# A change to a kernel

A Trainium2 kernel in raw Bass. Each change is traced through the code before it is run; then its result is given, and at the end why.

## The inputs

From the reference program:

~~~python
D_MODEL = 1024
BATCH = 1
SEQ = 512
DEPTH = 1
CHUNK = 64
QBLOCK = 128
A_HEADS = 8
A_HEAD_DIM = 64
A_WIDTH = A_HEADS * A_HEAD_DIM
KV_RANK = 128
IDX_HEADS = 8
IDX_DIM = 64
IDX_TOPK_MAX = 256
IDX_W_SCALE = (IDX_HEADS ** -0.5) * (IDX_DIM ** -0.5)
ATTN_SCALE = A_HEAD_DIM ** -0.5
NUM_BUCKETS = 32
MAX_DISTANCE = 128
B_HEADS = 4
B_KEY_DIM = 128
B_VAL_DIM = 128
B_WIDTH = B_HEADS * B_VAL_DIM
B_FDIM = B_HEADS * B_KEY_DIM
COL_AQ = A_WIDTH
COL_CKV = KV_RANK
COL_IQ = IDX_HEADS * IDX_DIM
COL_IK = IDX_DIM
COL_IW = IDX_HEADS
COL_HQ = B_FDIM
COL_HF = B_FDIM
COL_HI = B_WIDTH
COL_HG = B_WIDTH
IN_WIDTH = COL_AQ + COL_CKV + COL_IQ + COL_IK + COL_IW + COL_HQ + COL_HF + COL_HI + COL_HG
N_EXPERTS = 64
TOP_K = 8
N_GROUPS = 8
TOPK_GROUPS = 4
EXPERT_DIM = 256
SHARED_DIM = 256
ROUTED_SCALE = 2.5
MOE_BLOCK = 512
DEEPNORM_ALPHA = (2 * DEPTH) ** 0.25
DEEPNORM_BETA = (8 * DEPTH) ** -0.25
kernel_name = "hybrid_dsa_hgrn2_moe_deepnorm_adaln"
def setup_inputs(seed: int = 0) -> dict:
    key = jax.random.key(seed)
    ks = jax.random.split(key, 26)
    L, D = DEPTH, D_MODEL
    nrm = jax.random.normal
    f32 = jnp.float32
    return {
        "x": nrm(ks[0], (BATCH, SEQ, D), f32),
        "c": nrm(ks[1], (BATCH, D), f32),
        "w_ada": nrm(ks[2], (L, D, 6 * D), f32) * (0.1 * D ** -0.5),
        "b_ada": nrm(ks[3], (L, 6 * D), f32) * 0.02,
        "w_in": nrm(ks[4], (L, D, IN_WIDTH), f32) * D ** -0.5,
        "kv_norm_g": 1.0 + 0.02 * nrm(ks[5], (L, KV_RANK), f32),
        "w_uk": nrm(ks[6], (L, A_HEADS, A_HEAD_DIM, KV_RANK), f32) * KV_RANK ** -0.5,
        "w_uv": nrm(ks[7], (L, A_HEADS, KV_RANK, A_HEAD_DIM), f32) * (DEEPNORM_BETA * KV_RANK ** -0.5),
        "rel_bias": nrm(ks[8], (NUM_BUCKETS, A_HEADS), f32) * 0.5,
        "hgrn_lb": nrm(ks[9], (L, B_FDIM), f32),
        "gnorm_g": 1.0 + 0.02 * nrm(ks[10], (L, B_VAL_DIM), f32),
        "w_out": nrm(ks[11], (L, D, D), f32) * (DEEPNORM_BETA * D ** -0.5),
        "ln1_g": 1.0 + 0.02 * nrm(ks[12], (L, D), f32),
        "ln1_b": 0.02 * nrm(ks[13], (L, D), f32),
        "w_router": nrm(ks[14], (L, D, N_EXPERTS), f32) * D ** -0.5,
        "router_bias": 0.01 * nrm(ks[15], (L, N_EXPERTS), f32),
        "w_gate": nrm(ks[16], (L, N_EXPERTS, D, EXPERT_DIM), f32) * D ** -0.5,
        "w_up": nrm(ks[17], (L, N_EXPERTS, D, EXPERT_DIM), f32) * D ** -0.5,
        "w_down": nrm(ks[18], (L, N_EXPERTS, EXPERT_DIM, D), f32) * (DEEPNORM_BETA * EXPERT_DIM ** -0.5),
        "ws_gate": nrm(ks[19], (L, D, SHARED_DIM), f32) * D ** -0.5,
        "ws_up": nrm(ks[20], (L, D, SHARED_DIM), f32) * D ** -0.5,
        "ws_down": nrm(ks[21], (L, SHARED_DIM, D), f32) * (DEEPNORM_BETA * SHARED_DIM ** -0.5),
        "ln2_g": 1.0 + 0.02 * nrm(ks[22], (L, D), f32),
        "ln2_b": 0.02 * nrm(ks[23], (L, D), f32),
    }
def setup_inputs(seed=0):
    import zlib
    import numpy as np
    out = dict(_drawn_inputs(seed))
    spreads = {}
    factors = {'kv_norm_g': 5.013, 'gnorm_g': 2.901, 'ln2_g': 2.823, 'ln2_b': 2.909}
    for name, (base, spread) in spreads.items():
        noise = np.random.default_rng([zlib.crc32(name.encode()), seed]).standard_normal(out[name].shape)
        drawn = base * np.exp(spread * noise) if base else spread * noise
        out[name] = __import__('jax').numpy.asarray(drawn.astype(out[name].dtype))
    for name, factor in factors.items():
        out[name] = (out[name] * factor).astype(out[name].dtype)
    return out
~~~

## The kernel

This version passes the check below. Parts that the changes do not touch are left out, as marked.

~~~python
from contextlib import ExitStack
import concourse.bass as bass
import numpy as np
from concourse import mybir
F32 = mybir.dt.float32
BF16 = mybir.dt.bfloat16
F32R = mybir.dt.float32r
I32 = mybir.dt.int32
ALU = mybir.AluOpType
ACT = mybir.ActivationFunctionType
AX_X = mybir.AxisListType.X
P = 128
T, D = 512, 1024
NT = T // P
KD = D // P
# ... lines 16 to 18 left out
NE, ED, NG, TG, EK = 64, 256, 8, 4, 8
KF = ED // P
# ... lines 21 to 24 left out
NEG = -1.0e30
FILL = -3.0e38
TAKEN = -3.4e38
RING = 4
W = 512
NBIAS = 640
# ... lines 31 to 36 stand in the diff
    out = [(s // (2 * m) == t // (2 * m)) & (s % (2 * m) < m) & (t % (2 * m) >= m) for m in LEVELS]
    return np.stack(out + [s == t], 1).astype(np.uint8).reshape(P, -1)
def bucket_onehot():
    starts = [8, 12, 16, 23, 32, 46, 64, 91]
    out = np.zeros((32, NBIAS), np.float32)
    for m in range(NBIAS):
# ... lines 43 to 51 left out
def build(nc, x, c, w_ada, b_ada, w_in, kv_norm_g, w_uk, w_uv, rel_bias, hgrn_lb, gnorm_g, w_out,
          ln1_g, ln1_b, w_router, router_bias, w_gate, w_up, w_down, ws_gate, ws_up, ws_down,
          ln2_g, ln2_b, out):
# ... lines 55 to 65 left out
    u2_d = nc.dram_tensor("u2_rows", (T, D), F32).ap()
    y_d = nc.dram_tensor("expert_rows", (T * EK + P, D), F32).ap()
    with ExitStack() as ctx:
        def sb(name, shape, dt=F32, at=ctx):
            return at.enter_context(nc.sbuf_tensor(name, shape, dt))
        def sem(name):
            return ctx.enter_context(nc.semaphore(name))
        ps = [ctx.enter_context(nc.psum_tensor(f"ps{i}", [P, 512], F32)) for i in range(8)]
# ... lines 74 to 77 left out
        onesb = sb("onesb", [P, P], BF16)
        trib = sb("trib", [P, P], BF16)
        slot_row = sb("slot_row", [P, P])
        tok = sb("tok", [P, NT, 2], BF16)
        fk = sb("fk", [P, 2, HB * T])
        with ExitStack() as over:
# ... lines 84 to 89 stand in the diff
        stat = sb("stat", [P, 64])
        kT, qT = fk[:, 0, :], fk[:, 1, :]
        x1 = fk[:].rearrange("p a (b d) -> p (a b) d", d=D)
        mods = vg[:].rearrange("p t a n -> p (t a n)").rearrange("p (m d) -> p m d", d=D)
        lnrow = aqT[:].rearrange("p a t -> p (a t)").rearrange("p (m d) -> p m d", d=D)
        trunk = ctx.enter_context(ExitStack())
# ... lines 96 to 99 left out
        big1 = sb("big1", [P, 4, 1024], at=trunk)
# ... lines 101 to 121 left out
        vg4, fk4, ring1, ring2, ring3 = [a.rearrange("p j n -> p (j n)").rearrange("p (j n) -> p j n", n=D)
# ... lines 123 to 133 left out
        ke_tok = uT[:, 0:4, :]
        state = ya
        q_lat = uT
        biasT = big2[:].rearrange("p a (b n) -> p (a b) n", n=512)
        PT = big1[:].rearrange("p a (h n) -> p a h n", n=P)
        yaT = iqT
# ... lines 140 to 153 stand in the diff
        sel1 = sb("sel1", [P, 2, NT, P], BF16)
        gates = sb("gates", [P, NT, NE])
        akey = sb("akey", [P, NT, NE])
        posr = sb("posr", [P, NT, MAXPASS * NE + 8])
        idx = sb("idx", [P, 4], I32)
        low = sb("low", [P, 2])
# ... lines 160 to 162 left out
        rt = sb("rt", [P, 6, NT * NE])
        grp = sb("grp", [P, NT * 8 * 12])
        maskb = sb("maskb", [P, NT, NE], BF16)
        nit = sb("nit", [1, 2], I32)
        SHARED = 1
        u2T = wx[:].rearrange("p u a n -> p (u a n)")[:, RING * KD * W:(RING + 1) * KD * W].rearrange("p (b n) -> p b n", n=T)
# ... lines 169 to 237 left out
        ln_loaded = sem("ln_loaded")
# ... lines 239 to 241 left out
        x1_ready = sem("x1_ready")
# ... lines 243 to 245 left out
        v_seq = sem("v_seq")
        a_seq = sem("a_seq")
        p_seq = sem("p_seq")
        class Steps:
            def __init__(self, eng, own):
                self.eng, self.own, self.n = eng, own, 0
# ... lines 252 to 254 left out
            def wait(self):
                self.eng.wait_ge(self.own, self.n)
        units = [("ada", [(0, 0, 4)]), ("ada", [(0, 4, 8)]), ("ada", [(D, 0, 4)]), ("ada", [(D, 4, 6), (D, 6, 8)])]
# ... lines 258 to 262 left out
        for n, (kind, parts) in enumerate(units):
            filled[n % RING] += 16 * (1 if kind == "ada" else len(parts))
            full_at.append(filled[n % RING])
# ... lines 266 to 270 left out
        def unit_full(eng, n):
            eng.wait_ge(ring_full[n % RING], full_at[n])
        def unit_free(eng, n):
            if units[n][0] == "ada":
                eng.wait_ge(ada_used, used_before[n][0])
            else:
                eng.wait_ge(z_done, used_before[n][1])
# ... lines 278 to 283 left out
        def normalise(dve, step, r, dst, t):
# ... lines 285 to 295 left out
            step(dve.tensor_scalar(r, r, stat[:, 16:17], stat[:, 34:35], ALU.subtract, ALU.mult))
            step.wait()
        NB = UNROLL * 6
# ... lines 299 to 306 left out
        route_ready = sem("route_ready")
        tri8_ready = sem("tri8_ready")
        gu_done = sem("gu_done")
        silu_ready = sem("silu_ready")
        h_ready = sem("h_ready")
# ... lines 312 to 316 left out
        y2_done = sem("y2_done")
# ... lines 318 to 324 left out
        low_ready = sem("low_ready")
        idx_ready = sem("idx_ready")
        xg_zero = sem("xg_zero")
        gathered = [sem(f"gathered{i}") for i in range(2)]
        xt2_done = sem("xt2_done")
# ... lines 330 to 335 stand in the diff
        yg_summed = sem("yg_summed")
        diag_ready = sem("diag_ready")
        tile_taken = sem("tile_taken")
        scale_ready = sem("scale_ready")
        normed = sem("normed")
        row_out = sem("row_out")
        last_out = sem("last_out")
        out_stored = sem("out_stored")
        tri8 = sb("tri8", [P, 64])
        cnt = sb("cnt", [P, MAXPASS, NE])
        base = sb("base", [P, MAXPASS, NE])
# ... lines 347 to 353 stand in the diff
        wu_v = w_up[0].rearrange("e (p j) n -> e p (j n)", j=KD)
        wd_v = w_down[0].rearrange("e (p j) n -> e p (j n)", j=KF)
        VIRT = NT
        def slot_weights(s):
# ... lines 358 to 369 stand in the diff
                j = KD if src.shape[0] == D else KF
                sp.dma_start(dst, src.rearrange("(p j) n -> p (j n)", j=j)).then_inc(shared_loaded, 16)
            def load(s, e, parts=range(3)):
# ... lines 373 to 379 stand in the diff
                    load(0, 0)
# ... lines 381 to 388 stand in the diff
            for b_ in range(2):
                sp.wait_ge(gathered[b_], 16)
            load(1, 1, (0, 1))
            load(2, 2, (2,))
            load(3, 3, (0,))
            sp.wait_ge(y2_done, VIRT)
            load(1, 1, (2,))
            n_steps = steps(sp)
# ... lines 397 to 401 left out
            def first_row(col):
                return sp.value_load(base_i[0:1, bass.ds(col, 1)], min_val=0, max_val=T * EK)
            n16 = sp.snap(n_steps * 16)
            with sp.Fori(0, n_steps - UNROLL, UNROLL) as i:
                i16 = sp.snap(i * 16)
                for u in range(UNROLL):
                    done = sp.snap(i + (VIRT + u + 1))
                    stored = sp.snap(i16 + (u + 4) * 16)
                    row = first_row(i + u)
                    e = sp.snap((i + (UNROLL + u)) % NE)
                    sp.wait_ge(gu_done, done)
                    load(u, e, (0, 1))
                    sp.wait_ge(y2_done, done)
                    load(u, e, (2,))
                    store(u, row, done, stored)
            for u in range(UNROLL):
                done = sp.snap(n_steps + (VIRT + u + 1 - UNROLL))
                row = first_row(n_steps + (u - UNROLL))
# ... lines 420 to 425 stand in the diff
                else:
                    sp.wait_ge(last_out, 1)
                sp.dma_start(out_t[:, t, :], x1[:, t, :]).then_inc(out_stored, 16)
            sp.wait_ge(out_stored, 16 * NT)
        def pool_tail(pool):
# ... lines 431 to 438 left out
            pool.memset(posr[:, :, MAXPASS * NE:], -1.0e6).then_inc(xg_zero, 1)
# ... lines 440 to 451 left out
            n_steps = steps(pool)
            last, zero = pool.alloc_register("last_row"), pool.alloc_register("row_zero")
            pool.reg_mov(zero, 0)
            def expert(i, u):
                pool.wait_ge(idx_ready, i + (u + 3))
                pool.reg_add(last, zero, T - 1)
                gather((u + 2) % 4, u % 2, last)
            for u in range(UNROLL):
                expert(0, u)
                pool.wait_ge(y2_left, VIRT)
                pool.wait_ge(y2_right, VIRT)
# ... lines 463 to 465 left out
                pool.tensor_tensor(acc[:, u, :], acc[:, u, :], x1[:, u, :], ALU.add).then_inc(sum_ready, 1)
            with pool.Fori(UNROLL, n_steps, UNROLL) as i:
                for u in range(UNROLL):
                    expert(i, u)
            pool.wait_ge(y_stored, 16 * n_steps + 64)
# ... lines 471 to 477 stand in the diff
                    t, k = (m - NB) // EK, (m - NB) % EK
                    if k < ON_DVE:
                        pool.wait_ge(yg_added, t + 1)
                    else:
                        pool.wait_ge(yg_summed, ON_PE * t + (k - ON_DVE) // 2 * 2 + 2)
                pool.indirect_dma_start(out=yg[:, m % NB, :], out_offset=None, in_=y_d[0:T * EK, :],
                                        in_offset=bass.IndirectOffsetOnAxis(ap=slot8i[:, m:m + 1], axis=0),
                                        bounds_check=last, oob_is_err=False).then_inc(yg_loaded[m % NB // 2], 16)
# ... lines 486 to 491 stand in the diff
                act.wait_ge(gu_done, n + 1)
                if not isinstance(n, int) or n >= 2:
                    act.wait_ge(ht_done, n - 1)
                act.activation(hs[:, u % 2, :], ps[u % 2][:, 0:ED], ACT.Silu).then_inc(silu_ready, 1)
            def turned(n, u):
                act.wait_ge(ht_done, n + 1)
                if not isinstance(n, int) or n >= 2:
                    act.wait_ge(y2_done, n - 1)
                act.activation(hT_hi[:, u % 2, :, :], ps[4][:, 0:ED].rearrange("p (j n) -> p j n", n=P),
                               ACT.Copy).then_inc(ht_ready, 1)
            def shared_out(t):
                act.wait_ge(y2_done, t + 1)
                act.wait_ge(u2_stored[0], 32)
                act.wait_ge(u2_stored[1], 32)
                act.activation(acc[:, t, 0:512], ps[6][:], ACT.Copy).then_inc(y2_left, 1)
                act.activation(acc[:, t, 512:1024], ps[7][:], ACT.Copy).then_inc(y2_right, 1)
            silu_gate(0, 0)
            silu_gate(1, 1)
            turned(0, 0)
# ... lines 511 to 540 stand in the diff
                        act.wait_ge(yg_summed, d - DIAGS + 1)
                    g = t * EK + ON_DVE + d % ON_PE
                    act.activation(diag[:, d % DIAGS, :], ident[:], ACT.Copy, scale=gate8[:, g:g + 1]).then_inc(diag_ready, 1)
            act.wait_ge(gu_done, n_steps + VIRT)
            act.wait_ge(xt2_dve, n_steps + 1)
            act.wait_ge(xt2_act, n_steps + 1)
# ... lines 547 to 557 left out
                                   bias=stat[:, 16 * t + 13:16 * t + 14]).then_inc(normed, 1)
        def pe_tail(pe, turn_u2, router):
            def gate_up(n, u, s, lhs):
                if not isinstance(n, int) or n >= 2:
                    pe.wait_ge(h_ready, n - 1)
                for k, w in enumerate(slot_weights(s)[0:2]):
# ... lines 564 to 569 stand in the diff
                if not isinstance(n, int) or n >= 1:
                    pe.wait_ge(ht_lo_ready, n)
                for j in range(KF):
                    mm = pe.transpose(ps[4][:, j * P:(j + 1) * P], hs[:, u % 2, j::KF], ident[:])
                mm.then_inc(ht_done, 1)
            def down(n, u, s, weights):
                pe.wait_ge(ht_lo_ready, n + 1)
                pe.wait_ge(wd_ready, weights)
                if not isinstance(n, int) or n >= 1:
                    pe.wait_ge(y2_left, n)
                    pe.wait_ge(y2_right, n)
                hi, lo = (w[:].rearrange("p (j n) -> p j n", j=KF) for w in (wd_hi, wd_lo[s]))
                passes = [(a, w, j) for j in range(KF) for a, w in ((hT_hi, hi), (hT_hi, lo), (hT_lo, hi))]
                for half in range(2):
                    for k, (a, w, j) in enumerate(passes):
                        mm = pe.matmul(ps[6 + half][:], a[:, u % 2, j, :], w[:, j, half * 512:half * 512 + 512],
                                       start=(k == 0), stop=(k == len(passes) - 1))
                mm.then_inc(y2_done, 1)
            def places():
                pe.wait_ge(mask_ready, 1)
                for t in range(NT):
                    for q in range(t):
                        pe.matmul(ps[2][:, t * NE:(t + 1) * NE], onesb[:], maskb[:, q, :], start=(q == 0), stop=False)
                    pe.matmul(ps[2][:, t * NE:(t + 1) * NE], trib[:], maskb[:, t, :], start=(t == 0), stop=True)
                for t in range(NT):
                    mm = pe.matmul(ps[3][:, 0:NE], onesb[:], maskb[:, t, :], start=(t == 0), stop=(t == NT - 1))
                mm.then_inc(pos_done, 1)
            def tokens_of(n, k):
                pe.wait_ge(hot_ready, n + 1)
                if not isinstance(n, int) or n >= 1:
# ... lines 600 to 603 left out
            def turn_rows(buf):
# ... lines 605 to 607 left out
                mm.then_inc(xt2_done, 1)
            def shared_gate_up(t, first=0, last=2 * KD):
                if first == 0 and t >= 2:
                    pe.wait_ge(h_ready, t - 1)
                for m in range(first, last):
                    k, j = m // KD, m % KD
                    mm = pe.matmul(ps[t % 2][:, k * ED:(k + 1) * ED], u2T[:, j, t * P:(t + 1) * P],
                                   slot_weights(SHARED)[k][:, j, :], start=(j == 0), stop=(j == KD - 1))
                if last == 2 * KD:
                    mm.then_inc(gu_done, 1)
# ... lines 618 to 633 left out
            turn_h(2, 2)
            down(2, 2, SHARED, 1)
            pe.wait_ge(gathered[0], 16)
            turn_rows(0)
            turn_h(3, 3)
            down(3, 3, SHARED, 1)
# ... lines 640 to 649 stand in the diff
                    down(i + (VIRT + u - 1), u - 1, (u - 1) % UNROLL, i + (u + 1))
                turn_h(i + (VIRT + u), u)
            for u in range(UNROLL):
                expert(0, u)
            with pe.Fori(UNROLL, n_steps, UNROLL) as i:
                for u in range(UNROLL):
                    expert(i, u)
            down(n_steps + (VIRT - 1), UNROLL - 1, UNROLL - 1, n_steps + 1)
            pe.wait_ge(xt2_act, n_steps + 1)
            pe.wait_ge(xt2_dve, n_steps + 1)
            for t in range(NT):
                if t >= 2:
                    pe.wait_ge(tile_taken, t - 1)
                for k in range(ON_DVE, EK):
# ... lines 664 to 666 left out
                    for half in range(2):
                        mm = pe.matmul(ps[2 * (t % 2) + half][:], diag[:, d % DIAGS, :],
                                       yg[:, m % NB, half * 512:half * 512 + 512], start=(k == ON_DVE), stop=(k == EK - 1))
                    mm.then_inc(yg_summed, 1)
        def dve_tail(dve, step):
# ... lines 672 to 674 left out
                step(ins)
                step.wait()
            def gate_times_up(n, u):
                dve.wait_ge(silu_ready, n + 1)
                dve.tensor_tensor(hs[:, u % 2, :], hs[:, u % 2, :], ps[u % 2][:, ED:2 * ED], ALU.mult).then_inc(h_ready, 1)
            def weights_low(s, n):
# ... lines 681 to 686 stand in the diff
                                  hT_hi[:, u % 2, :, :].bitcast(F32), ALU.subtract).then_inc(ht_lo_ready, 1)
            weights_low(SHARED, 1)
            dve.wait_ge(rout_exp, 1)
            dve.wait_ge(tri8_ready, 2)
            seq(dve.tensor_scalar(sc, sc, 1.0, None, ALU.add))
            seq(dve.reciprocal(sc, sc))
            seq(dve.tensor_tensor(sel.rearrange("p (t e) -> p t e", e=NE), sc.rearrange("p (t e) -> p t e", e=NE),
                                  rbias[:].unsqueeze(1).broadcast_to([P, NT, NE]), ALU.add))
            for g in range(G):
                step(dve.max(grp[:, 8 * g:8 * g + 8], sel[:, 8 * g:8 * g + 8]))
            step.wait()
            seq(dve.tensor_tensor(gs[:, 0:G], grp[:, 0:8 * G:8], grp[:, 1:8 * G:8], ALU.add))
            gate_times_up(0, 0)
            g4 = gs[:, 0:G].rearrange("p (t g) -> p t g", g=NG)
            other = g4.unsqueeze(2).broadcast_to([P, NT, NG, NG])
            this = g4.unsqueeze(3).broadcast_to([P, NT, NG, NG])
# ... lines 703 to 705 left out
            seq(dve.tensor_tensor(tmp2.rearrange("p (t n) -> p t n", n=NG * NG), tmp2.rearrange("p (t n) -> p t n", n=NG * NG),
                                  tri8[:].unsqueeze(1).broadcast_to([P, NT, NG * NG]), ALU.mult))
            seq(dve.tensor_tensor(tmp, tmp, tmp2, ALU.add))
            seq(dve.tensor_reduce(gs[:, G:2 * G], tmp.rearrange("p (g h) -> p g h", h=NG), AX_X, ALU.add))
            seq(dve.tensor_scalar(gs[:, 2 * G:3 * G], gs[:, G:2 * G], float(TG), None, ALU.is_lt))
            seq(dve.tensor_scalar(gs[:, 3 * G:4 * G], gs[:, 2 * G:3 * G], -1.0, -FILL, ALU.add, ALU.mult))
            grouped = lambda a: a.rearrange("p (g e) -> p g e", e=8)
            seq(dve.tensor_tensor(grouped(sel), grouped(sel), gs[:, 2 * G:3 * G].unsqueeze(2).broadcast_to([P, G, 8]), ALU.mult))
            seq(dve.tensor_tensor(grouped(sel), grouped(sel), gs[:, 3 * G:4 * G].unsqueeze(2).broadcast_to([P, G, 8]), ALU.add))
            for t in range(NT):
                step(dve.max(grp[:, 8 * t:8 * t + 8], sel[:, t * NE:(t + 1) * NE]))
            step.wait()
            for t in range(NT):
                step(dve.match_replace(sel[:, t * NE:(t + 1) * NE], grp[:, 8 * t:8 * t + 8], sel[:, t * NE:(t + 1) * NE], TAKEN))
# ... lines 720 to 722 left out
            turned_low(0, 0)
# ... lines 724 to 726 left out
            e_rows = lambda a: a.unsqueeze(1).broadcast_to([P, NT, NE])
            by_e = lambda a: a.rearrange("p (t e) -> p t e", e=NE)
            SHIFT = 1.0e6
            def shifted_places():
                dve.wait_ge(pos_done, 1)
                dve.wait_ge(xg_zero, 3)
                seq(dve.scalar_tensor_tensor(out=tmp2, in0=m_, scalar=SHIFT, in1=ps[2][:, 0:NT * NE], op0=ALU.mult, op1=ALU.add))
                seq(dve.tensor_scalar(posr[:, :, 0:NE], by_e(tmp2), -SHIFT, None, ALU.add))
            def counts():
                for r in range(MAXPASS):
                    step(dve.tensor_scalar(cnt[:, r, :], ps[3][:, 0:NE], float(-P * r), 0.0, ALU.add, ALU.max))
                seq(dve.tensor_reduce(grp[0:1, 40:41], ps[3][0:1, 0:NE], AX_X, ALU.max))
            def passes():
                for r in range(1, MAXPASS):
                    step(dve.tensor_scalar(posr[:, :, r * NE:(r + 1) * NE], by_e(tmp2), -SHIFT - P * r, None, ALU.add))
                seq(dve.tensor_scalar(cnt[:], cnt[:], float(P), None, ALU.min))
                seq(dve.tensor_copy(grow[:], ones[:, 0:1].broadcast_to([P, MAXPASS * NE])))
                seq(dve.tensor_tensor_scan(flat(base), grow[:], flat(cnt), 0.0, ALU.mult, ALU.add))
                seq(dve.tensor_tensor(flat(base), flat(base), flat(cnt), ALU.subtract))
                seq(dve.tensor_copy(base_i[:], base[0:1].rearrange("p r e -> p (r e)")))
                seq(dve.tensor_scalar(grp[0:1, 41:42], grp[0:1, 40:41], float(P), None, ALU.is_gt))
# ... lines 748 to 754 stand in the diff
                seq(dve.reciprocal(grp[:, 36:40], grp[:, 32:36]))
                seq(dve.scalar_tensor_tensor(out=gates[:], in0=gates[:], scalar=ROUTED_SCALE,
                                             in1=grp[:, 36:40].unsqueeze(2).broadcast_to([P, NT, NE]), op0=ALU.mult, op1=ALU.mult))
            def slot_keys():
                seq(dve.scalar_tensor_tensor(out=by_e(tmp), in0=by_e(tmp2), scalar=1.0 - SHIFT, in1=e_rows(base[:, 0, :]),
                                             op0=ALU.add, op1=ALU.add))
                for r in range(1, MAXPASS):
                    seq(dve.tensor_tensor(cnt[:, 0, :], base[:, r, :], base[:, r - 1, :], ALU.subtract))
                    seq(dve.tensor_scalar(cnt[:, 0, :], cnt[:, 0, :], float(-P), None, ALU.add))
# ... lines 764 to 767 left out
            def output_slots(tiles):
                for t in tiles:
                    seq(dve.max(slot8[:, t, :], akey[:, t, :]))
                    seq(dve.tensor_scalar(slot8i[:, t * EK:(t + 1) * EK], slot8[:, t, :], -1.0, None, ALU.add))
                    hit = rt[:, 4:6, :].rearrange("p a n -> p (a n)").rearrange("p (k e) -> p k e", e=NE)
                    seq(dve.tensor_tensor(hit, akey[:, t, :].unsqueeze(1).broadcast_to([P, EK, NE]),
                                          slot8[:, t, :].unsqueeze(2).broadcast_to([P, EK, NE]), ALU.is_equal))
                    seq(dve.tensor_tensor(hit, hit, gates[:, t, :].unsqueeze(1).broadcast_to([P, EK, NE]), ALU.mult))
                    seq(dve.tensor_reduce(gate8[:, t * EK:(t + 1) * EK], hit, AX_X, ALU.add))
            def one_hots(n, col, k):
                if not isinstance(n, int) or n >= 2:
                    dve.wait_ge(idx_done, n - 1)
                dve.tensor_tensor(sel1[:, k % 2, :, :], slot_row[:].unsqueeze(1).broadcast_to([P, NT, P]),
                                  col.broadcast_to([P, NT, P]), ALU.is_equal).then_inc(hot_ready, 1)
            def indices(n, k):
                dve.wait_ge(idx_done, n + 1)
                dve.tensor_scalar(low[:, k % 2:k % 2 + 1], ps[5][:, 1:2], float(OOB), None, ALU.add).then_inc(low_ready, 1)
# ... lines 785 to 788 left out
            one_hots(1, posr[:, :, 1:2], 1)
            counts()
            indices(0, 0)
            turned_low(1, 1)
            indices(1, 1)
# ... lines 794 to 805 stand in the diff
                dve.wait_ge(y2_done, i + (VIRT + u + 1))
# ... lines 807 to 830 stand in the diff
                dve.wait_ge(r_std, NT + t + 1)
                seq(dve.reciprocal(st[:, 14:15], st[:, 15:16]))
                dve.scalar_tensor_tensor(out=st[:, 13:14], in0=st[:, 12:13], scalar=-1.0, in1=st[:, 14:15],
                                         op0=ALU.mult, op1=ALU.mult).then_inc(scale_ready, 1)
            dve.wait_ge(sum_ready, NT)
            dve.wait_ge(ln_loaded, 64)
            for t in range(NT):
# ... lines 838 to 859 left out
                if t >= 1:
                    dve.wait_ge(normed, t)
                    seq(dve.tensor_tensor(acc[:, t - 1, :], acc[:, t - 1, :], lnrow[:, 0, :], ALU.mult))
                    dve.tensor_tensor(x1[:, t - 1, :], acc[:, t - 1, :], lnrow[:, 1, :], ALU.add).then_inc(row_out, 1)
# ... lines 864 to 866 left out
            seq(dve.tensor_tensor(r, r, lnrow[:, 0, :], ALU.mult))
            dve.tensor_tensor(x1[:, NT - 1, :], r, lnrow[:, 1, :], ALU.add).then_inc(last_out, 1)
        block = ctx.enter_context(nc.Block())
        @block.sync
        def _(sp):
            def load_unit(n):
# ... lines 873 to 875 left out
                if kind == "ada":
                    slot = ring[:, n % RING, :, :].rearrange("p j n -> p (j n)").rearrange("p (j n) -> p j n", n=D)
                    for k, (col, j0, j1) in enumerate(parts):
                        sp.dma_start(slot[:, j0 % 4:j0 % 4 + j1 - j0, :], ada_v[:, j0:j1, col:col + D])\
# ... lines 880 to 884 left out
            def load_rows(k):
                sp.dma_start(row_buf[k], ada_v[:, 4 * (k % 2):4 * (k % 2) + 4, (2 + k // 2) * D:(3 + k // 2) * D])\
# ... lines 887 to 912 left out
            sp.dma_start(vbias_d, vb.unsqueeze(1).broadcast_to([HA, P, NBIAS])).then_inc(vb_stored, 16)
# ... lines 914 to 948 left out
        def _(act):
# ... lines 950 to 957 left out
            small_load(bcol[:], b_ada[0, 0:2 * D].rearrange("(m p j) -> p m j", m=2, j=KD))
            act.wait_ge(ring_full[1], 16)
            small_load(kvg[:], kv_norm_g[0:1, :].broadcast_to([P, R]))
            small_load(gng[:], gnorm_g[0:1, :].broadcast_to([P, DK]))
# ... lines 962 to 965 left out
            small_load(rbias[:], router_bias[0:1, :].broadcast_to([P, NE]))
# ... lines 967 to 974 left out
            def evac(dst, func=ACT.Identity, src=None, scale=1.0):
                n = zc[0]
                act.wait_ge(z_done, n + 1)
                act.activation(dst, ps[n % 4][:] if src is None else src(ps[n % 4]), func, scale=scale).then_inc(z_evac, 1)
# ... lines 979 to 982 left out
            for t in range(NT):
                act.wait_ge(z_done, zc[0] + 1)
                act.activation(iw[:, t, :], ps[zc[0] % 4][:, 0:8], ACT.Copy, scale=IDX_SCALE)
# ... lines 986 to 996 left out
            act.activation(vb[:, 0:512], ps[5][0:HA, :], ACT.Copy)
            act.activation(vb[:, 512:NBIAS], ps[6][0:HA, 0:128], ACT.Copy).then_inc(vb_ready, 1)
# ... lines 999 to 1024 left out
            for n, dst in enumerate(rest):
# ... lines 1026 to 1031 left out
                if n == 2:
                    act.wait_ge(ct_done, 1)
                    act.activation(cT[:], ps[4][:], ACT.Copy).then_inc(ct_ready, 1)
# ... lines 1035 to 1037 left out
            for c_ in range(NT - 1):
                act.wait_ge(ket_done, c_ + 1)
                act.activation(ke_tok[:, c_, :], ps[c_][:], ACT.Copy).then_inc(ket_ready, 1)
# ... lines 1041 to 1047 left out
            def latent_query(i):
# ... lines 1049 to 1052 left out
                act.activation(q_lat[:, h, :], ps[2 + i % 2][:], ACT.Copy, scale=ATTN_SCALE).then_inc(ql_ready, 1)
            def features(c_):
# ... lines 1055 to 1057 left out
                act.activation(ybT[:, :, c_ * P:(c_ + 1) * P], ps[c_ % 2][:].rearrange("p (h n) -> p h n", n=P),
                               ACT.Copy).then_inc(ybt_ready, 1)
# ... lines 1060 to 1073 left out
            for m in range(3):
                act.dma_start(mods[:, m, :], mods_d[2 * m:2 * m + 2, :].rearrange("u n -> (u n)").unsqueeze(0).broadcast_to([P, D]))\
                    .then_inc(mods_loaded, 16)
            act.dma_start(mods[:, 3, :], b_ada[0:1, 5 * D:6 * D].broadcast_to([P, D])).then_inc(mods_loaded, 16)
# ... lines 1078 to 1080 left out
            act.dma_start(lnrow[:, 0, :], ln1_g[0:1, :].broadcast_to([P, D])).then_inc(ln_loaded, 16)
            act.dma_start(lnrow[:, 1, :], ln1_b[0:1, :].broadcast_to([P, D])).then_inc(ln_loaded, 16)
            for s in range(NSTEP):
# ... lines 1084 to 1093 left out
                if 0 <= s - 1 < NT * HA:
# ... lines 1095 to 1099 left out
                    act.activation(PT[:, 0:b + 1, h, :],
                                   ps[2 + n % 2][:, 0:P * (b + 1)].rearrange("p (k n) -> p k n", n=P),
                                   ACT.Copy).then_inc(pt_ready, 1)
                if s >= 2 and (s - 2) % 4 == 3 and s - 2 < NT * HA:
# ... lines 1104 to 1107 left out
                    act.activation(oT[:, g % 2, :], ps[4 + g % 2][:], ACT.Copy).then_inc(ot_ready, 1)
                if s >= 4 and (s - 4) % 8 == 7 and s - 4 < NT * HA:
                    b = (s - 4) // 8
                    act.wait_ge(yat_done, b + 1)
                    act.activation(yaT[:, :, b * P:(b + 1) * P], ps[7][:].rearrange("p (k n) -> p k n", n=P),
                                   ACT.Copy).then_inc(yat_ready, 1)
            for t in range(NT + 1):
# ... lines 1115 to 1117 left out
                if t >= 1:
                    for k in range(2):
                        act.wait_ge(u2t_done, 2 * t + k - 1)
                        act.activation(u2T[:, 4 * k:4 * k + 4, (t - 1) * P:t * P],
                                       ps[4 + k][:].rearrange("p (j n) -> p j n", n=P), ACT.Copy).then_inc(u2t_ready, 1)
            act.wait_ge(shared_loaded, 48)
            act.wait_ge(u2_ready, NT)
            act.activation(wd_hi[:], flat_weights(SHARED)[2], ACT.Copy).then_inc(wd_hi_ready, 1)
            act_tail(act)
        @block.tensor
        def _(pe):
# ... lines 1129 to 1152 left out
            def feature_tile(unit, col):
                bank = z_bank()
                for j in range(KD):
                    if unit == Z0 and col == 0:
                        pe.wait_ge(ut_ready, j + 1)
                    mm = pe.matmul(bank[:], ring[:, unit % RING, j, col:col + P], uT[:, j, :],
                                   start=(j == 0), stop=(j == KD - 1))
                mm.then_inc(z_done, 1)
            def token_tile(unit, t, col, w):
                bank = z_bank()
                for j in range(KD):
                    mm = pe.matmul(bank[:, 0:w], uT[:, j, t * P:(t + 1) * P], ring[:, unit % RING, j, col:col + w],
# ... lines 1165 to 1351 left out
            def router(t):
# ... lines 1353 to 1355 left out
                for j in range(KD):
                    mm = pe.matmul(ps[6][:, t * NE:(t + 1) * NE], u2T[:, j, t * P:(t + 1) * P], wr[:, j, :],
# ... lines 1358 to 1377 left out
        def _(dve):
            step = Steps(dve, v_seq)
            def ada_terms(w, j0, dst, used, late=False):
                for j in range(j0, j0 + 4):
# ... lines 1382 to 1387 left out
                    if j == j0 + 3:
                        ins.then_inc(used, 1)
# ... lines 1390 to 1417 left out
            for n in range(4):
# ... lines 1419 to 1421 left out
                ada_terms(ring[:, n, :, :].rearrange("p j n -> p (j n)").rearrange("p (j n) -> p j n", n=D), 4 * (n % 2),
# ... lines 1423 to 1476 left out
            dve.scalar_tensor_tensor(out=ke, in0=kT, scalar=0.0, in1=qe, op0=ALU.min,
                                     op1=ALU.subtract).then_inc(lf_dve, 1)
# ... lines 1479 to 1487 left out
            def merge(L):
                li = len(LEVELS) if L == 0 else L - 1
                for h in range(HB):
                    dve.wait_ge(att_done, 4 * L + h + 1)
                    dve.copy_predicated(at_[:, h * 512:(h + 1) * 512].rearrange("p (c n) -> p c n", n=P),
                                        lmask[:, li, :].unsqueeze(1).broadcast_to([P, NT, P]),
                                        ps[4 + h][:].rearrange("p (c n) -> p c n", n=P)).then_inc(att_used, 1)
            for l, m in enumerate(LEVELS):
# ... lines 1496 to 1498 left out
                dve.tensor_tensor(dec.rearrange("p (n w) -> p n w", w=2 * m), bv,
                                  bv[:, :, m - 1:m].broadcast_to([P, HB * T // (2 * m), 2 * m]),
                                  ALU.subtract).then_inc(dif_ready, 1)
# ... lines 1502 to 1519 left out
            dve.tensor_tensor(dec.rearrange("p (n w) -> p n w", w=P), bv, bv[:, :, P - 1:P].broadcast_to([P, 16, P]),
                              ALU.subtract).then_inc(dif_ready, 1)
# ... lines 1522 to 1524 left out
            for t in range(NT):
                v = vg[:, t, 1, :].rearrange("p (h n) -> p h n", n=DK)
                step(dve.tensor_tensor(v, v, gng[:].unsqueeze(1).broadcast_to([P, HB, DK]), ALU.mult))
# ... lines 1528 to 1542 left out
            for c_ in range(NT):
# ... lines 1544 to 1554 left out
                step(dve.tensor_tensor(adaacc[:, 0, :].rearrange("p (h n) -> p h n", n=DK),
                                       ps[4 + c_ % 2][:].rearrange("p (h n) -> p h n", n=DK),
                                       small[:, 28:32].unsqueeze(2).broadcast_to([P, HB, DK]), ALU.mult))
# ... lines 1558 to 1563 left out
            for s in range(NSTEP):
# ... lines 1565 to 1574 left out
                if s >= 3 and (s - 3) % 8 == 7 and s - 3 < NT * HA:
# ... lines 1576 to 1582 left out
                    dve.tensor_tensor(ya[:].rearrange("p (h e) -> p h e", e=DA),
                                      ps[6][:].rearrange("p (h e) -> p h e", e=DA),
                                      small[:, 96 + 8 * b:104 + 8 * b].unsqueeze(2).broadcast_to([P, HA, DA]),
# ... lines 1586 to 1588 left out
            dve.wait_ge(ln_loaded, 32)
            step(dve.tensor_tensor(r1[:, 0, :], lnrow[:, 1, :], mods[:, 2, :], ALU.mult))
            step.wait()
            step(dve.tensor_tensor(mods[:, 1, :], mods[:, 1, :], r1[:, 0, :], ALU.add))
            step(dve.tensor_tensor(mods[:, 2, :], mods[:, 2, :], lnrow[:, 0, :], ALU.mult))
            step.wait()
            for t in range(NT):
# ... lines 1596 to 1617 left out
                step(dve.tensor_tensor(r, r, lnrow[:, 0, :], ALU.mult))
                step.wait()
                dve.tensor_tensor(x1[:, t, :], r, lnrow[:, 1, :], ALU.add).then_inc(x1_ready, 1)
                dve.wait_ge(x1_ready, t + 1)
            dve_tail(dve, step)
def kernel(**inputs):
# ... lines 1624 to 1627 left out
    names = ["x", "c", "w_ada", "b_ada", "w_in", "kv_norm_g", "w_uk", "w_uv", "rel_bias", "hgrn_lb", "gnorm_g", "w_out",
             "ln1_g", "ln1_b", "w_router", "router_bias", "w_gate", "w_up", "w_down", "ws_gate", "ws_up", "ws_down",
             "ln2_g", "ln2_b"]
    arrays, args = {}, []
    for name in names:
        a = _np.ascontiguousarray(inputs[name])
        arrays[f"in_{name}"] = a
        args.append(nc.dram_tensor(f"in_{name}", a.shape, mybir.dt.from_np(a.dtype), kind="ExternalInput").ap())
    out = nc.dram_tensor("out_0", (1, T, D), F32, kind="ExternalOutput").ap()
# ... lines 1637 to 1640 left out
~~~

## The check

Each version is built for the chip and then run in the instruction-level simulator with its race detector on. The run must end, and the outputs must be finite and agree with the reference within bounds. A version can fail by a data race, a semaphore race, a deadlock, NaN or inf, wrong values, a read of memory that it has not written, or a refusal by the build. The simulator fills memory that was never written with NaN and refuses most reads of bytes that still belong to an earlier tile.

## Change 1, to the kernel above

~~~diff
--- before.py
+++ after.py
@@ -31,6 +31,7 @@
 LEVELS = [64, 32, 16, 8, 4, 2, 1]
 MAXPASS = NT
 UNROLL = 4
+J3 = 4
 OOB = 4096
 def level_masks():
     s, t = np.arange(P)[:, None], np.arange(P)[None, :]
@@ -84,6 +85,8 @@
             wd_hi = sb("wd_hi", [P, KF * D], F32R, at=over)
             hT_lo = sb("hT_lo", [P, 2, KF, P], F32R, at=over)
         vg = sb("vg", [P, NT, 2, 512])
+        with ExitStack() as over:
+            gu_hi = sb("gu_hi", [P, 2, J3, ED], F32R, at=over)
         aqT = sb("aqT", [P, 4, T])
         rbias = sb("rbias", [P, NE])
         wr = sb("wr", [P, KD, NE])
@@ -140,14 +143,18 @@
         r1, u2 = big1[:, 0:2, :], big1[:, 2:4, :]
         trunk.close()
         with ExitStack() as over:
-            wd_lo = []
+            gu_lo, wd_lo = [], []
             for s in range(UNROLL):
-                sb(f"over_gate_up{s}", [P, 4 * D], at=over)
+                gu_lo.append(sb(f"gu_lo{s}", [P, 2, KD, ED], F32R, at=over))
                 wd_lo.append(sb(f"wd_lo{s}", [P, KF * D], F32R, at=over))
         wx = sb("wx", [P, UNROLL, 6, D])
         acc = sb("acc", [P, NT, D])
         xg = sb("xg", [P, 2, D])
-        xT = sb("xT", [P, 2, KD, P])
+        with ExitStack() as over:
+            xT_hi = sb("xT_hi", [P, J3, P], F32R, at=over)
+            xT_lo = sb("xT_lo", [P, J3, P], F32R, at=over)
+        xT = sb("xT", [P, 2 * J3 + KD - J3, P])
+        xT_raw = xT[:, 2 * J3:, :]
         yb_ = sb("yrow", [P, 2, D])
         hs = sb("hs", [P, 2, ED])
         hT_hi = sb("hT_hi", [P, 2, KF, P], F32R)
@@ -330,6 +337,11 @@
         xt2_act = sem("xt2_act")
         xt2_dve = sem("xt2_dve")
         w_full = [sem(f"w_full{i}") for i in range(UNROLL)]
+        gu_full = [sem(f"gu_full{i}") for i in range(UNROLL)]
+        hi_used = sem("hi_used")
+        xt_raw_ready = sem("xt_raw_ready")
+        gu_hi_ready = sem("gu_hi_ready")
+        gu_lo_ready = sem("gu_lo_ready")
         y_stored = sem("y_stored")
         yg_loaded = [sem(f"yg_loaded{i}") for i in range(NB // 2)]
         yg_added = sem("yg_added")
@@ -347,7 +359,7 @@
         grow = sb("grow", [P, MAXPASS * NE])
         base_i = sb("base_i", [1, MAXPASS * NE], I32)
         yg = wx[:].rearrange("p a b d -> p (a b) d")
-        diag = xT[:].rearrange("p a j n -> p (a j) n")
+        diag = xT
         def pair_loaded(eng, m):
             eng.wait_ge(yg_loaded[m % NB // 2], 32 * (m // NB + 1))
         wg_v = w_gate[0].rearrange("e (p j) n -> e p (j n)", j=KD)
@@ -358,12 +370,15 @@
             w = wx[:, s, :, :].rearrange("p a n -> p (a n)")
             return (w[:, 0:2048].rearrange("p (j n) -> p j n", j=KD), w[:, 2048:4096].rearrange("p (j n) -> p j n", j=KD),
                     w[:, 4096:6144].rearrange("p (j n) -> p j n", j=KF))
+        def gate_up_weights(s):
+            return wx[:, s, 0:4, :].rearrange("p a n -> p (a n)").rearrange("p (k j n) -> p k j n", k=2, j=KD)
         def flat_weights(s):
             w = wx[:, s, :, :].rearrange("p a n -> p (a n)")
             return w[:, 0:2048], w[:, 2048:4096], w[:, 4096:6144]
         def steps(eng):
             eng.wait_ge(route_ready, 1)
-            return eng.value_load(nit[0:1, 0:1], min_val=NE, max_val=MAXPASS * NE)
+            more = eng.value_load(nit[0:1, 0:1], min_val=0, max_val=(MAXPASS - 1) * NE)
+            return eng.snap(more + NE)
         def sync_tail(sp):
             sp.wait_ge(rows_used, ROWS)
             for dst, src in zip(flat_weights(SHARED), (ws_gate[0], ws_up[0], ws_down[0])):
@@ -373,7 +388,7 @@
                 for k in parts:
                     dst, src = flat_weights(s)[k], (wg_v, wu_v, wd_v)[k]
                     sp.dma_start(dst, src[e] if isinstance(e, int) else src[bass.ds(e, 1)].rearrange("o p n -> (o p) n"))\
-                        .then_inc(w_full[s], 16)
+                        .then_inc(w_full[s] if k == 2 else gu_full[s], 16)
             for t in range(NT):
                 if t == NT - 1:
                     sp.wait_ge(wo_done, NT)
@@ -381,8 +396,6 @@
                 sp.wait_ge(u2_ready, t + 1)
                 sp.dma_start(u2_d[t * P:(t + 1) * P, :], u2[:, t % 2, :]).then_inc(u2_stored[t % 2], 16)
             sp.wait_ge(x1_ready, NT)
-            sp.dma_start(lnrow[:, 0, :], ln2_g[0:1, :].broadcast_to([P, D])).then_inc(ln_loaded, 16)
-            sp.dma_start(lnrow[:, 1, :], ln2_b[0:1, :].broadcast_to([P, D])).then_inc(ln_loaded, 16)
             load(2, 2, (0, 1))
             load(3, 3, (1, 2))
             sp.wait_ge(gu_done, VIRT)
@@ -420,6 +433,8 @@
                 stored = n16 + u * 16
                 done = sp.snap(sp.to_reg(done), min_val=1, max_val=1024)
                 store(u, row, done, stored)
+            sp.dma_start(lnrow[:, 0, :], ln2_g[0:1, :].broadcast_to([P, D])).then_inc(ln_loaded, 16)
+            sp.dma_start(lnrow[:, 1, :], ln2_b[0:1, :].broadcast_to([P, D])).then_inc(ln_loaded, 16)
             for t in range(NT):
                 if t < NT - 1:
                     sp.wait_ge(row_out, t + 1)
@@ -471,7 +486,8 @@
             for b_ in range(2):
                 pool.wait_ge(gathered[b_], 8 * n_steps + 16)
             for s in range(UNROLL):
-                pool.wait_ge(w_full[s], 12 * n_steps)
+                pool.wait_ge(w_full[s], 4 * n_steps)
+                pool.wait_ge(gu_full[s], 8 * n_steps)
             pool.reg_add(last, zero, T * EK - 1)
             for m in range(NT * EK):
                 if m >= NB:
@@ -486,6 +502,14 @@
         def act_tail(act):
             def weights_high(s):
                 act.activation(wd_hi[:], flat_weights(s)[2], ACT.Copy).then_inc(wd_hi_ready, 1)
+            def gate_up_high(s, loaded, used):
+                act.wait_ge(gu_full[s], loaded)
+                if used is not None:
+                    act.wait_ge(hi_used, used)
+                act.activation(gu_hi[:], gate_up_weights(s)[:, :, 0:J3, :], ACT.Copy).then_inc(gu_hi_ready, 1)
+            def rows_high(n):
+                act.wait_ge(xt2_done, n + 1)
+                act.activation(xT_hi[:], ps[2][:, 0:J3 * P].rearrange("p (j n) -> p j n", n=P), ACT.Copy).then_inc(xt2_act, 1)
             act.wait_ge(rout_done, 1)
             act.activation(rt[:, 0, :], ps[6][:, 0:NT * NE], ACT.Exp, scale=-1.0).then_inc(rout_exp, 1)
             def silu_gate(n, u):
@@ -511,30 +535,40 @@
             shared_out(0)
             turned(1, 1)
             shared_out(1)
+            act.wait_ge(x1_ready, NT)
+            gate_up_high(0, 32, None)
             silu_gate(2, 2)
             silu_gate(3, 3)
             turned(2, 2)
             shared_out(2)
-            act.wait_ge(xt2_done, 1)
-            act.activation(xT[:, 0, 0:4, :], ps[2][:].rearrange("p (j n) -> p j n", n=P), ACT.Copy).then_inc(xt2_act, 1)
+            rows_high(0)
             turned(3, 3)
             shared_out(3)
             n_steps = steps(act)
-            def expert(i, u):
+            def expert(i, u, more=True):
+                first = isinstance(i, int)
+                if not first or u >= 1:
+                    act.wait_ge(y2_done, i + (VIRT + u - 1))
+                    act.wait_ge(w_full[(u - 1) % UNROLL], 4 * i + (16 if u >= 1 else 0))
+                    weights_high((u - 1) % UNROLL)
+                    turned(i + (VIRT + u - 1), u - 1)
+                if more:
+                    gate_up_high((u + 1) % UNROLL, 8 * i + (32 if u < UNROLL - 1 else 64), i + (u + 1))
                 silu_gate(i + (VIRT + u), u)
-                act.wait_ge(xt2_done, i + (u + 2))
-                act.activation(xT[:, (u + 1) % 2, 0:4, :], ps[2][:].rearrange("p (j n) -> p j n", n=P),
-                               ACT.Copy).then_inc(xt2_act, 1)
-                act.wait_ge(y2_done, i + (VIRT + u))
-                act.wait_ge(w_full[u], 12 * i + 48)
-                weights_high(u)
-                turned(i + (VIRT + u), u)
+                rows_high(i + (u + 1))
             for u in range(UNROLL):
                 expert(0, u)
                 act.activation(x1[:, u, :], x1[:, u, :], ACT.Copy, scale=ALPHA).then_inc(x1_scaled, 1)
-            with act.Fori(UNROLL, n_steps, UNROLL) as i:
+            with act.Fori(UNROLL, n_steps - UNROLL, UNROLL) as i:
                 for u in range(UNROLL):
                     expert(i, u)
+            tail = act.snap(act.to_reg(n_steps - UNROLL), min_val=NE - UNROLL, max_val=MAXPASS * NE)
+            for u in range(UNROLL):
+                expert(tail, u, u < UNROLL - 1)
+            act.wait_ge(y2_done, n_steps + (VIRT - 1))
+            act.wait_ge(w_full[UNROLL - 1], 4 * n_steps)
+            weights_high(UNROLL - 1)
+            turned(n_steps + (VIRT - 1), UNROLL - 1)
             def diagonals(t):
                 for d in range(ON_PE * t, ON_PE * (t + 1)):
                     if d >= DIAGS:
@@ -564,6 +598,18 @@
                     for j in range(KD):
                         mm = pe.matmul(ps[u % 2][:, k * ED:(k + 1) * ED], lhs(j), w[:, j, :],
                                        start=(j == 0), stop=(j == KD - 1))
+                mm.then_inc(gu_done, 1)
+            def gate_up_split(n, u):
+                pe.wait_ge(h_ready, n - 1)
+                pe.wait_ge(gu_lo_ready, n - VIRT + 1)
+                raw = gate_up_weights(u)
+                bank = ps[u % 2][:].rearrange("p (k n) -> p k n", n=ED)
+                for j in range(J3):
+                    for k, (a, w) in enumerate(((xT_hi, gu_hi), (xT_hi, gu_lo[u]), (xT_lo, gu_hi))):
+                        mm = pe.matmul(bank, a[:, j, :], w[:, :, j, :], start=(j == 0 and k == 0), stop=False)
+                mm.then_inc(hi_used, 1)
+                for j in range(J3, KD):
+                    mm = pe.matmul(bank, xT_raw[:, j - J3, :], raw[:, :, j, :], start=False, stop=(j == KD - 1))
                 mm.then_inc(gu_done, 1)
             def turn_h(n, u):
                 pe.wait_ge(h_ready, n + 1)
@@ -640,10 +686,8 @@
             n_steps = steps(pe)
             def expert(i, u):
                 tokens_of(i + (u + 2), u)
-                pe.wait_ge(w_full[u], 12 * i + 48)
-                pe.wait_ge(xt2_act, i + (u + 1))
                 pe.wait_ge(xt2_dve, i + (u + 1))
-                gate_up(i + (VIRT + u), u, u, lambda j: xT[:, u % 2, j, :])
+                gate_up_split(i + (VIRT + u), u)
                 pe.wait_ge(gathered[(u + 1) % 2], 8 * i + 16 * ((u + 1) // 2 + 1))
                 turn_rows((u + 1) % 2)
                 if not isinstance(i, int) or u >= 1:
@@ -681,6 +725,17 @@
                 w = flat_weights(s)[2]
                 dve.wait_ge(wd_hi_ready, n)
                 dve.tensor_tensor(wd_lo[s][:], w, wd_hi[:].bitcast(F32), ALU.subtract).then_inc(wd_ready, 1)
+            def gate_up_low(s, n):
+                dve.wait_ge(gu_hi_ready, n + 1)
+                dve.tensor_tensor(gu_lo[s][:, :, 0:J3, :], gate_up_weights(s)[:, :, 0:J3, :], gu_hi[:].bitcast(F32),
+                                  ALU.subtract).then_inc(gu_lo_ready, 1)
+            def rows_low(n):
+                dve.wait_ge(xt2_done, n + 1)
+                dve.tensor_copy(xT_raw, ps[3][:, 0:(KD - J3) * P].rearrange("p (j n) -> p j n", n=P)).then_inc(xt_raw_ready, 1)
+                dve.wait_ge(xt_raw_ready, n + 1)
+                dve.wait_ge(xt2_act, n + 1)
+                dve.tensor_tensor(xT_lo[:], ps[2][:, 0:J3 * P].rearrange("p (j n) -> p j n", n=P), xT_hi[:].bitcast(F32),
+                                  ALU.subtract).then_inc(xt2_dve, 1)
             def turned_low(n, u):
                 dve.wait_ge(ht_ready, n + 1)
                 dve.tensor_tensor(hT_lo[:, u % 2, :, :], ps[4][:, 0:ED].rearrange("p (j n) -> p j n", n=P),
@@ -748,7 +803,7 @@
                 for k in (2, 3):
                     seq(dve.tensor_scalar(grp[0:1, 42:43], grp[0:1, 40:41], float(k * P), None, ALU.is_gt))
                     seq(dve.tensor_tensor(grp[0:1, 41:42], grp[0:1, 41:42], grp[0:1, 42:43], ALU.add))
-                dve.tensor_scalar(nit[0:1, 0:1], grp[0:1, 41:42], float(NE), float(NE), ALU.mult, ALU.add).then_inc(route_ready, 1)
+                dve.tensor_scalar(nit[0:1, 0:1], grp[0:1, 41:42], float(NE), None, ALU.mult).then_inc(route_ready, 1)
             def gate_values():
                 seq(dve.tensor_tensor(gf, sc, m_, ALU.mult))
                 seq(dve.tensor_reduce(grp[:, 32:36], gates[:], AX_X, ALU.add))
@@ -794,12 +849,12 @@
             one_hots(2, posr[:, :, 2:3], 0)
             gate_values()
             passes()
+            gate_up_low(0, 0)
             gate_times_up(2, 2)
             slot_keys()
             gate_times_up(3, 3)
             turned_low(2, 2)
-            dve.wait_ge(xt2_done, 1)
-            dve.tensor_copy(xT[:, 0, 4:8, :], ps[3][:].rearrange("p (j n) -> p j n", n=P)).then_inc(xt2_dve, 1)
+            rows_low(0)
             turned_low(3, 3)
             n_steps = steps(dve)
             def rows_out(i, u):
@@ -807,24 +862,30 @@
                 dve.wait_ge(y_stored, 16 * i + (16 * u + 48))
                 dve.tensor_tensor(yb_[:, u % 2, 0:512], ps[6][:], mods[:, 3, 0:512], ALU.mult).then_inc(y2_left, 1)
                 dve.tensor_tensor(yb_[:, u % 2, 512:1024], ps[7][:], mods[:, 3, 512:1024], ALU.mult).then_inc(y2_right, 1)
-            def expert(i, u):
+            def expert(i, u, more=True):
                 indices(i + (u + 2), u + 2)
                 col = slice(u + 3, u + 4) if isinstance(i, int) else bass.ds(i + (u + 3), 1)
                 one_hots(i + (u + 3), posr[:, :, col], u + 1)
+                if not isinstance(i, int) or u >= 1:
+                    weights_low((u - 1) % UNROLL, i + (u + 1))
+                    turned_low(i + (VIRT + u - 1), u - 1)
+                if more:
+                    gate_up_low((u + 1) % UNROLL, i + (u + 1))
                 gate_times_up(i + (VIRT + u), u)
-                dve.wait_ge(xt2_done, i + (u + 2))
-                dve.tensor_copy(xT[:, (u + 1) % 2, 4:8, :],
-                                ps[3][:].rearrange("p (j n) -> p j n", n=P)).then_inc(xt2_dve, 1)
+                rows_low(i + (u + 1))
                 if not isinstance(i, int) or u >= 1:
                     rows_out(i, u - 1)
-                weights_low(u, i + (u + 2))
-                turned_low(i + (VIRT + u), u)
             for u in range(UNROLL):
                 expert(0, u)
                 output_slots((u,))
-            with dve.Fori(UNROLL, n_steps, UNROLL) as i:
+            with dve.Fori(UNROLL, n_steps - UNROLL, UNROLL) as i:
                 for u in range(UNROLL):
                     expert(i, u)
+            tail = dve.snap(dve.to_reg(n_steps - UNROLL), min_val=NE - UNROLL, max_val=MAXPASS * NE)
+            for u in range(UNROLL):
+                expert(tail, u, u < UNROLL - 1)
+            weights_low(UNROLL - 1, n_steps + 1)
+            turned_low(n_steps + (VIRT - 1), UNROLL - 1)
             rows_out(n_steps, -1)
             def scales(t):
                 st = stat[:, 16 * t:16 * t + 16]
~~~

### Trace

1. Hunks in order.
- `J3 = 4`.
- `gu_hi` [P,2,4,256] F32R (8 KiB per partition) laid in an inner ExitStack after `vg` (16 KiB), so the later `aqT`, `rbias`, `wr` and so on share its bytes.
- `gu_lo{s}` named in place of the placeholder `over_gate_up{s}`, same 16 KiB; `wx` lies over it.
- `xT_hi`, `xT_lo` (2 KiB each) under `xT`, now [P,12,P]; `xT_raw = xT[:, 8:12]`; `diag = xT`.
- New semaphores `gu_full[4]`, `hi_used`, `xt_raw_ready`, `gu_hi_ready`, `gu_lo_ready`.
- `steps`: loads `nit` and adds NE; DVE writes `nit` without the NE.
- SP: gate/up loads count on `gu_full`; the ln2 loads move to the end.
- Pool: final waits split.
- ACT, PE, DVE: expert bodies rewritten; on ACT and DVE, `down` halves shifted one expert later and last loop trip peeled.

2. Layout. How can `gu_lo` and `wx` share bytes? `with ExitStack() as over:` frees at exit, and `wx` is allocated next. If so, `gu_lo{0}` starts where `wx` starts. The four pairs take 4*(16+8) = 96 KiB, and `wx` takes 4*6*4 = 96 KiB. So `gu_lo[s]` covers exactly `wx[:, s, 0:4, :]`, and `wd_lo[s]` covers `wx[:, s, 4:6, :]`. The subtraction is in place: `gu_lo[s][:, :, 0:J3, :]` written from `gate_up_weights(s)[:, :, 0:J3, :]`, both with the same [k, j, n] order and offsets k*2048 + j*256 + n. Element for element in place, as `weights_low` already does for `wd_lo`. This is a two-source op, which has no 2-port mode by the Trainium skill's VectorE page, so no half-split overlap arises.

3. `xT_hi` is `xT[:,0:4]`, `xT_lo` is `xT[:,4:8]`, raw is `xT[:,8:12]`. `xT` shrinks from 8 KiB to 6 KiB. `diag[:, d % DIAGS, :]` needs DIAGS ≤ 12; the old view gave 16. DIAGS is on an omitted line (perhaps defined there), and `ON_PE` too. Whether it exceeds 12 cannot be read. If it was derived from a shape it adapts; no printed line sets it.

4. `gu_hi` occupies 8 KiB after `vg`: `aqT` is [P,4,512] F32 = 8 KiB, exactly. So `gu_hi` lies on `aqT`, which is `lnrow` ([P,2,1024]). `lnrow` holds ln1 rows until the DVE trunk ends at `x1[:, t, :] ... x1_ready`. First `gu_hi` write: `act.wait_ge(x1_ready, NT)` then `gate_up_high(0, 32, None)`. Closed, since x1_ready=4 follows the last `lnrow` read. Is `aqT` used by other parties late? ln2 loads moved after the loops on SP. They must follow the last PE read of `gu_hi`: SP's last `store(u, row, done, stored)` presumably follows an output copy of the last expert, itself after `y2_done` of it, and PE's `gate_up_split` of that expert comes before. `done` = n_steps+VIRT for u=3. `store` is omitted, but its `done` argument and the DMA of `yb_` require y2_left/right from DVE, which follows the last down. Closed on those lines. `dve.wait_ge(ln_loaded, 64)` is still met.

5. SP's `x1_ready` wait precedes `load(2,2,(0,1))`. Counts on `gu_full[s]`: for slot 0, `load(0, 0)` gives 32; slot 1: the shared weights used `shared_loaded`, then `load(1, 1, (0, 1))` gives 32 and `load(1,1,(2,))` 16 on `w_full`; slot 2: (0,1) then (2,): 32 and 16; slot 3: (1,2) then (0,): 32 and 16. In the loop each trip adds 32 and 16. Trip count n_steps/4-1; total gu_full = 32*n/4 = 8n, w_full = 4n. Pool's waits agree.

6. ACT's `gate_up_high((u+1)%4, 8*i + (32 if u<3 else 64), i+u+1)`: i=0,u=0 slot 1 needs 32; u=3 slot 0 needs 64, the second load. i=4,u=0: 64. Right. Tail i=n-4: u=0..2 want 8n-32+32 = 8n. Right; u=3 has `more=False`. `w_full[(u-1)%4] ≥ 4i+16` for u≥1, and for u=0 slot 3 of the previous trip: 4i (i=4: 16). Right. After the loop, 4n. Right.

7. Reload hazard: SP waits `gu_done ≥ i+VIRT+u+1` before loading (0,1) into slot u. PE's `gate_up_split(n)` increments `gu_done` after reading gu_lo and raw; DVE's and ACT's reads precede through `gu_lo_ready`. Closed. `y2_done` for part 2 likewise.

8. Is the `gu_hi` single buffer safe? ACT waits `hi_used ≥ i+u+1` before writing expert n+1's high part; PE increments after the j<4 matmuls of expert i+u. DVE's read of the previous `gu_hi` was before `gu_lo_ready`, which PE waited on. Closed. The wait on the first `gate_up_high(0, 32, None)` uses x1_ready.

9. `xT_hi` overwrite: `rows_high(i+u+1)` waits `xt2_done ≥ i+u+2`, incremented by `turn_rows` after `gate_up_split` on PE. The skill's TensorE page says matmuls complete in program order, so the reads are done. `xT_raw` and `xT_lo` likewise. PSUM: ps[2] is read by ACT, then by DVE after `xt2_act ≥ n+1`; ps[3] by DVE. ACT on ps[2], DVE on ps[3] at once: distinct banks. Next `turn_rows` writes ps[2], ps[3] after `xt2_dve` via `gate_up_split`. Closed. PE waits only `xt2_dve`, which follows xt_raw and xt2_act. `dve.wait_ge(xt_raw_ready, n+1)` covers DVE's own copy.

10. Initial `rows_low(0)`: ACT does `rows_high(0)` after `shared_out(2)`. PE: `down(2,..)`, `turn_rows(0)`, `turn_h(3,3)`. DVE `rows_low(0)` then `turned_low(3,3)`. ACT `turned(3,3)`. No cycle there. ACT `gate_up_high(0, 32, None)` sits before `silu_gate(2,2)`; needs `load(0,0)`, which SP issues in the u2 loop. x1_ready comes from the DVE trunk. Closed. DVE: `gate_up_low(0,0)` after `passes()`; ACT reaches gu_hi after `shared_out(1)`, which needs turned_low(1,1), earlier. Closed.

11. Loop deadlock. PE expert(u): tokens, gate_up_split(n), turn_rows(u+1), down(n-1), turn_h(n). ACT(u): `y2_done ≥ i+VIRT+u-1` (down n-2), weights_high(n-1), turned(n-1) needs ht_done from turn_h(n-1), prior; gate_up_high waits hi_used of n; silu n; rows_high needs turn_rows. DVE: indices and one_hots, weights_low(n-1), turned_low(n-1), gate_up_low(next), gate_times_up, rows_low, rows_out(n-1) needs y2_done. PE's down(n-1) needs wd_ready = i+u+1 and ht_lo_ready = i+VIRT+u; both precede. At u=0,i=0 nothing is done, and `down(3,3)` was earlier. wd_ready: SHARED is 1, expert 0 gives 2 at u=1: `i+(u+1)`=2. `weights_low` waits `wd_hi_ready ≥ 2`. Closed. y2_left for down(n-1): rows_out(n-2) in the previous DVE trip. Does `turn_rows` gate on Pool's `gathered`, which depends on `idx_ready`, i.e. `indices(i+u+2)`? That needs idx_done of `tokens_of(i+u+2)`, already issued. Closed.

12. ps[4] hazards: `turned` copies ps[4], DVE subtracts it, PE's `turn_h(n)` waits `ht_lo_ready ≥ n`. `turned` waits `y2_done ≥ n-1` for its slot. Closed.

13. ps[u%2] accumulation: one `start` at j=0,k=0 covers the whole 512-column bank, since `bank` is [P,2,256] and w is [P,2,256]; the rest `start=False`. One group. The group mixes F32R with F32 operands: `xT_hi`/`gu_hi` both F32R, raw both F32, each matmul consistent. Output 512 columns. gate in 0:ED, up in ED:2*ED, as `silu_gate` and `gate_times_up` read. `gate_up_split`'s `h_ready ≥ n-1` orders both readers of that bank.

14. F32R data of `gu_lo`: gu_hi is written as rounded F32R, the remainder too; lo*lo dropped, as in `down`. Row ordering matches between `turn_rows` blocks 0..3 in ps[2] and 4..7 in ps[3].

15. `nit` now 0..192, `more + NE`; `n_steps - UNROLL` for the Fori end; first trip 4, last 56 for n=64. Tail snap at 60 lies within [60,256]. `bass.ds(i+u+3, 1)`: 66 at tail, within MAXPASS*NE+8. `tail` supports `tail + int`, `4*tail`: as `4 * i` on an expression. `nit` written by `tensor_scalar(..., None, ALU.mult)` is legal as elsewhere.

16. Weighing. Spots not fixed by print: DIAGS against 12 rows, and `store`. `diag` is written after `xt2` waits; the riskiest access is `gu_hi` over `lnrow`, closed by the `x1_ready` wait and the moved ln2 loads. No printed line fails; the forecast is a pass, with some doubt on DIAGS.

Verdict before the run: it passes the check (chance of passing: 77 in 100).

### Result

The version passed the check. It also gave the right result on a Trainium2 chip.

## Why change 1 passed

A near version failed with a data race:

~~~text
RaceCondition: Single-core race (core 0)
WRITE(wx) without proper synchronization with prior op READ(big1) which is DVE instruction #441, but this WRITE is only synchronized with DVE instructions through #439. The current op is SDMA packets on HWDGE queue of SP (qSPDynamicHW) engines 0,1,2,3,4,5,6,7,8,9,10,11,12,13,14,15 (#40 on engine 0).
Prior Instruction I-4236 : DVE TensorTensor wait:S[v_seq]>=240 out=[dt.float32@fk_set+3072:[[4096, 128], [1, 1024]]] in=[dt.float32@big1_set+1024:[[4096, 128], [1, 1024]], dt.float32@aqT_set+1024:[[2048, 128], [1, 1024]]] op=AluOpType.add  update:S[x1_ready]++1
[cut]
~~~

From that version to this one:

~~~diff
--- before.py
+++ after.py
@@ -396,4 +396,5 @@
                 sp.wait_ge(u2_ready, t + 1)
                 sp.dma_start(u2_d[t * P:(t + 1) * P, :], u2[:, t % 2, :]).then_inc(u2_stored[t % 2], 16)
+            sp.wait_ge(x1_ready, NT)
             load(2, 2, (0, 1))
             load(3, 3, (1, 2))
~~~

The SP queue could most easily have broken. `wx` is allocated after `trunk.close()`, so it can take bytes that `big1`, a trunk buffer, held. The message confirms the overlap: a `wx` write by SP meets a `READ(big1)`.

That read is the closing add of the last tile. `fk_set+3072` is `x1[:, 3, :]`, `big1_set+1024` is `r1[:, 1, :]` and `aqT_set+1024` is `lnrow[:, 1, :]`. Its own update is `x1_ready`. The near version's SP knew DVE only through #439, while the add is #441. Its last printed DVE wait on SP, `sp.wait_ge(u2_ready, t + 1)`, likely accounts for #439.

Change 1 moves out the two ln2 loads that stood directly after `sp.wait_ge(x1_ready, NT)`. The wait therefore looks as if it could move with them, but it also stands ahead of `load(2, 2, (0, 1))` and `load(3, 3, (1, 2))`. Here it stays, and `x1_ready` reaches 4 only after that add. Which load the message means is not printed; one of these two is likely.

The rule comes from the message: a DMA write into reused bytes must wait for the engine's last read. ACT's separate `act.wait_ge(x1_ready, NT)` guards `gu_hi` over `lnrow`. It does not hold SP's queue.

The trace in hindsight. The forecast was right. Step 4 decided much of it: `gu_hi` shares 8 KiB with `lnrow`, ordered by ACT's `x1_ready` wait and the late ln2 loads. But the access that the near version broke was missed. Step 5 says "SP's `x1_ready` wait precedes `load(2,2,(0,1))`" and uses that only for counts, and step 16 ranks `gu_hi` as riskiest. No step sets the first `wx` writes against `big1`. Recounted, the slot totals 8n and 4n, the `wd_ready` value 2 and the last trip at 56 hold. Step 1 overstates the sharing: `gu_hi` and `aqT` are both 8 KiB, so `gu_hi` lies on `aqT` alone, as step 4 says, and not on `rbias` or `wr`. Step 11 is one index too far: by the `gathered` counts, the `turn_rows` of that expert waits for the gather of `i+u+1`, and so for `indices(i+u+1)`; its conclusion still holds. The pass settles the doubt about `diag`: its 12 rows suffice in the simulator. Step 4 rested on the left-out `store`, step 14 on the left-out body of `turn_rows`, and step 3 on an unseen `DIAGS`.

To carry over. When loads are moved away from a wait on a DMA queue, check each later load on that queue for reused bytes whose last reader that wait covered, and keep the wait ahead of them.
